# A change to a kernel

A Trainium2 kernel in raw Bass. Each change is traced through the code before it is run; then its result is given, and at the end why.

## The inputs

From the reference program:

~~~python
D_MODEL = 1024
BATCH = 1
SEQ = 2048
DEPTH = 1
DEC_BATCH = 8
DEC_SEQ = 4
PAST_LEN = 8192
PAGE_SIZE = 128
HEAD_DIM = 64
MIX_WIDTH = D_MODEL
ATTN_SCALE = HEAD_DIM ** -0.5
H_A = MIX_WIDTH // 4 // HEAD_DIM
HKV_A = H_A // 2
WIN_A = 128
H_C = MIX_WIDTH // 4 // HEAD_DIM
HKV_C = H_C
C_BRANCHES = ((128, 1), (512, 4), (2048, 16))
WIN_C_MAX = 2048
D_INNER_B = MIX_WIDTH // 2
SSM_HEAD_DIM = 64
H_B = D_INNER_B // SSM_HEAD_DIM
SSM_GROUPS = 2
D_STATE = 128
CONV_K = 4
CONV_DIM = D_INNER_B + 2 * SSM_GROUPS * D_STATE
SSD_CHUNK = 128
D_FF = 4 * D_MODEL
NUM_BUCKETS = 32
REL_MAX_DIST = 2048
BLOCK = 128
EPS = 1e-6
IN_SPLITS = (H_A * HEAD_DIM, HKV_A * HEAD_DIM, HKV_A * HEAD_DIM,
             H_C * HEAD_DIM, HKV_C * HEAD_DIM, HKV_C * HEAD_DIM,
             D_INNER_B, CONV_DIM, H_B)
IN_COLS = sum(IN_SPLITS)
kernel_name = "hymba_swa_ssd_dilated_decoder_step"
~~~

The reference program's inputs, by name, type and shape:

~~~text
x_prompt: float32 [1, 2048, 1024]
x_sample: float32 [8, 4, 1024]
cache_a_k: float32 [1, 8, 128, 2, 64]
cache_a_v: float32 [1, 8, 128, 2, 64]
cache_c_k: float32 [1, 8, 2048, 4, 64]
cache_c_v: float32 [1, 8, 2048, 4, 64]
state_ssm: float32 [1, 8, 8, 64, 128]
state_conv: float32 [1, 8, 3, 1024]
norm_mix_g: float32 [1, 1024]
w_in: float32 [1, 1024, 2824]
a_q_norm_g: float32 [1, 64]
a_k_norm_g: float32 [1, 64]
a_sinks: float32 [1, 4]
c_q_norm_g: float32 [1, 64]
c_k_norm_g: float32 [1, 64]
rel_bias: float32 [32, 8]
conv_w: float32 [1, 4, 1024]
conv_b: float32 [1, 1024]
dt_bias: float32 [1, 8]
a_log: float32 [1, 8]
d_skip: float32 [1, 8]
ssm_norm_g: float32 [1, 512]
w_out: float32 [1, 1024, 1024]
norm_mlp_g: float32 [1, 1024]
w_up: float32 [1, 1024, 4096]
w_down: float32 [1, 4096, 1024]
~~~

## The kernel

This version passes the check below. Parts that the changes do not touch are left out, as marked.

~~~python
from contextlib import ExitStack
import collections
import itertools
import math
import numpy as np
import concourse.bass as bass
from concourse import mybir
from concourse.alu_op_type import AluOpType as ALU
ACT = mybir.ActivationFunctionType
AX = mybir.AxisListType
F32 = mybir.dt.float32
F16 = mybir.dt.float16
BF16 = mybir.dt.bfloat16
P = 128
D = 1024
KT = D // P
SEQ, DEC_N, DEC_T = 2048, 8, 4
NS = DEC_N * DEC_T
TOK = SEQ + NS
NT = SEQ // P
HD = 64
STATE = 128
HB = 8
# ... lines 24 to 28 left out
WS = 64.0
HS = 4.0
EPS = 1e-6
NEG = -1e30
# ... lines 33 to 35 left out
OROW = 264
class Alloc:
    def __init__(self, nc, ctx, stage, before=None):
        self.nc, self.ctx, self.stage, self.before = nc, ctx, stage, before
        self.own = []
        if before is not None:
            ctx.callback(before.release)
    def sb(self, name, shape, dt=F32):
        return self.ctx.enter_context(self.nc.sbuf_tensor(f"{self.stage}_{name}", shape, dt))
    def ps(self, name, shape, dt=F32):
        return self.ctx.enter_context(self.nc.psum_tensor(f"{self.stage}_{name}", shape, dt))
    def sem(self, name):
        self.own.append(self.nc.alloc_semaphore(f"{self.stage}_{name}"))
        return self.own[-1]
    def sems(self, name, n):
        return [self.sem(f"{name}{i}") for i in range(n)]
# ... lines 52 to 66 left out
def tokens(nc, io, before):
    with ExitStack() as ctx:
        a = Alloc(nc, ctx, "tok", before)
        BLOCKS = ((1024, 4, P), (SEQ, 1, NS), (1536, 4, P), (0, 4, P), (512, 4, P))
        NBK, SMP = len(BLOCKS), 1
        NTURN, NPROD, RW, RT = 2, 6, 4, 4
# ... lines 73 to 76 left out
        z_raw = a.sb("z_raw", [P, 2, 8, P])
# ... lines 78 to 92 left out
        ident = a.sb("ident", [P, P])
# ... lines 94 to 112 left out
        squared, logged, rms_ready, turn_done, uh_ready, ul_ready, us_ready = (
            a.sem(s) for s in ("squared", "logged", "rms_ready", "turn_done", "uh_ready", "ul_ready", "us_ready"))
        spread_done, rb_ready, xs_ready, un_ready, xs_out = (
            *(a.sem(s) for s in ("spread_done", "rb_ready", "xs_ready", "un_ready")), a.sems("xs_out", 2))
# ... lines 117 to 162 left out
        tile_no, order, need, last_use = {}, {}, {}, {}
# ... lines 164 to 174 left out
        for kind, n, j, q in units:
# ... lines 176 to 610 left out
def settle(nc, io, before):
    with ExitStack() as ctx:
        a = Alloc(nc, ctx, "settle", before)
        with nc.Block() as block:
            @block.gpsimd
            def _(pool):
# ... lines 617 to 624 stand in the diff
def core(nc, io, before):
    with ExitStack() as ctx:
        a = Alloc(nc, ctx, "core", before)
        with ExitStack() as early:
            early.enter_context(nc.sbuf_tensor("core_pu", [P, 2, 2, KT, BW], F16))
            pu = before.left
            conv_raw = early.enter_context(nc.sbuf_tensor("core_conv_raw", [P, KT, 515], F32))
            col = early.enter_context(nc.sbuf_tensor("core_col", [P, 2, 4, 512], F32))
            cw = early.enter_context(nc.sbuf_tensor("core_cw", [P, KT, 4], F32))
            cb = early.enter_context(nc.sbuf_tensor("core_cb", [P, KT], F32))
            cw_last = early.enter_context(nc.sbuf_tensor("core_cw_last", [P, KT], F32))
            upper_s = early.enter_context(nc.sbuf_tensor("core_upper_s", [NS, NS], F32))
            same_s = early.enter_context(nc.sbuf_tensor("core_same_s", [NS, NS], F32))
# ... lines 638 to 645 stand in the diff
        r_lo = a.sb("r_lo", [P, HF, BW], F16)
        ssum = a.sb("ssum", [P, BW])
# ... lines 648 to 654 stand in the diff
        piece = a.sb("piece", [P, 10 * P])
# ... lines 656 to 661 stand in the diff
        g = a.sb("g", [P, KT])
        eps = a.sb("eps", [P, 1])
        sink = a.sb("sink", [P, 4])
        halo = a.sb("halo", [P, KT, 3])
        dense = [a.ps(f"dense{i}", [P, 512]) for i in range(NDENSE)]
        spare = [a.ps(f"spare{i}", [P, 512]) for i in range(NSPARSE)]
        kept_w = io["kept_w"]
        const_in, ident_in, taps_in, made, mix_in = (a.sem(s) for s in ("const_in", "ident_in", "taps_in", "made", "mix_in"))
        raw_in, ring_in, kept, x_in = a.sems("raw_in", RW), a.sems("ring_in", R), a.sems("kept", R), a.sems("x_in", XR)
        hi_split, lo_split = a.sem("hi_split"), a.sem("lo_split")
        out_done, out_added, out_sq, summed, total_done, total_log, rs_ready = (
            a.sem(s) for s in ("out_done", "out_added", "out_sq", "summed", "total_done", "total_log", "rs_ready"))
        un_ready, uh_ready, ul_ready = a.sem("un_ready"), a.sem("uh_ready"), a.sem("ul_ready")
        up_done, r_ready, r2_ready, rh_ready, rl_ready, down_done, down_added = (
# ... lines 676 to 681 stand in the diff
        v_hi = a.sb("v_hi", [P, RV, 4, HD + 1], F16)
        v_lo = a.sb("v_lo", [P, RV, 4, HD + 1], F16)
        p = a.sb("p", [P, 4, 2 * P])
        p_hi = a.sb("p_hi", [P, 8, P], F16)
# ... lines 686 to 706 left out
        xdt = a.sb("xdt", [P, 512])
        xte = a.sb("xte", [P, 512])
# ... lines 709 to 716 stand in the diff
        m_lo = a.sb("m_lo", [P, 4, P], F16)
        dt_in, dt_step, dt_act, dt_sum, state_out = (a.sem(s) for s in ("dt_in", "dt_step", "dt_act", "dt_sum", "state_out"))
        rows_out, rows_in = a.sem("rows_out"), a.sem("rows_in")
        decay_of = nc.dram_tensor("scratch_decay", (P, P), F32).ap()
        chunk_in, m_out = a.sems("chunk_in", 2), a.sem("m_out")
        x_turned, b_turned, cb_done, b_ready, x_ready, low_ready, grown_ready, seg_ready, dec_ready, mix_ready, c_ready = (
            a.sem(s) for s in ("x_turned", "b_turned", "cb_done", "b_ready", "x_ready", "low_ready", "grown_ready", "seg_ready", "dec_ready",
# ... lines 724 to 751 left out
        KEPT_V, LOW_Q, BIASED, SCORED, TOPPED, SCALED, LOW_P, ADDED, LOW_O = 2, 3, 4, 5, 8, 13, 14, 15, 16
        arrived = list(itertools.accumulate([16 * (4, 2)[i % 2] for i in range(16)] + [16 * (2, 1)[i % 2] for i in range(16)]))
        N_RAW = 72
        js = a.sb("js", [P, 4, OROW])
# ... lines 756 to 770 left out
        ss_in, ss_pe, ss_act, ss_dve, ss_pool, ss_out = (a.sem(s) for s in ("ss_in", "ss_pe", "ss_act", "ss_dve", "ss_pool", "ss_out"))
        SX_PE, SB_PE, SCB_PE, SD_PE, SY_PE, SG_PE, SH_PE = 1, 2, 3, 4, 5, 7, (6, 8, 9, 10)
        SB_ACT, SGROWN, SDEC, SSQ, SLOG, SRMS, SHI = 1, 2, 3, 4, 5, 6, 7
# ... lines 774 to 779 stand in the diff
            a.sem(s) for s in ("col_done", "col_taken", "tap", "conv_done", "silu_done", "conv_out", "halo_set"))
        mix_of = [io[s].rearrange("(k p) t -> p k t", p=P) for s in ("mix_hi", "mix_lo")]
# ... lines 782 to 790 left out
        def tiles_of_block(b):
            out = []
            for kind in range(3):
                for t in range(4):
                    n, before_it, step = (4 * b + t) * P, (4 * b + t - 1) * P, 1
                    if kind == 2:
                        n, before_it, step = b * 512 + t, (b - 1) * 512 + t, 4
# ... lines 798 to 813 left out
        def joins(b):
            out = []
# ... lines 816 to 821 stand in the diff
            for slot in att_slots(0, att_end[0]):
                beside[at].append(slot)
                at += 3
# ... lines 825 to 836 left out
            for n in range(4):
                for i in range(12):
                    for quarter in range(4):
# ... lines 840 to 845 left out
                        if n == 3 and quarter == 3 and i in (9, 10):
                            yield "ahead", i - 9, 0, 0
            yield "silu", 3, 2, 0
            for n in sorted(beside):
                yield from beside[n]
# ... lines 851 to 857 stand in the diff
                    for c in range(4 * b + 4, 4 * b + 8):
                        x1, x2, x3 = scan_parts(c)
# ... lines 860 to 876 left out
                for q in range(4):
# ... lines 878 to 883 stand in the diff
                            yield from next(beside, [])
                            continue
                        if i >= 1:
                            yield "y", b, i - 1, 0
# ... lines 888 to 900 stand in the diff
        order, bank_of, need, last_use = {}, {}, {}, {}
        counts = collections.Counter()
        def claim(key, bank, sem, n):
            if bank in last_use:
                need.setdefault(key, []).append(last_use[bank])
            last_use[bank] = (sem, n)
        for kind, b, i, k in units:
# ... lines 908 to 990 left out
        y_no = {(kind, b, i): n + 1 for n, (kind, b, i) in enumerate((kind, b, i) for kind, b, i, _ in units if kind in ("y", "tail"))}
        y_count = {(b, i): n for n, (b, i) in enumerate((b, i) for kind, b, i, _ in units if kind == "y")}
        def free(eng, *key):
# ... lines 994 to 999 stand in the diff
            kind, b, i = slot_at[q]
            return {"out": i, "up": 8 + i, "down": 40 + i, "col": 72 + (4 + i if i < 8 else i - 8)}[kind]
        def raw_src(q):
# ... lines 1003 to 1007 left out
            rows, c = (i // KT) * HF * P, i % KT
# ... lines 1009 to 1025 left out
        with nc.Block() as block:
            @block.sync
            def _(sp):
# ... lines 1029 to 1174 left out
                def load_biases(kind):
# ... lines 1176 to 1179 left out
                    for hh in range(4):
                        rows = slice(NS * hh, NS * hh + NS)
# ... lines 1182 to 1184 left out
                def load_values(n, j):
# ... lines 1186 to 1189 left out
                    src = io["c_v"][n, :, :].rearrange("k (t c) -> k t c", c=256)[:, :, j * P:(j + 1) * P]
# ... lines 1191 to 1193 left out
                def store_sampled():
                    for tile, dst, ready in ((so_hi, io["mix_hi"], (smp_copied, COPY_O)), (so_lo, io["mix_lo"], (smp_step, LOW_O))):
# ... lines 1196 to 1198 left out
                        sp.dma_start(dst[768:1024, SEQ:TOK].rearrange("(j p) t -> p j t", p=P), tile[:, 2:4, :]).then_inc(smp_out, 16)
                def give(kind, b, i):
                    sp.wait_ge(y_act if i % 2 else y_dve, y_taken[kind, b, i])
                    if kind == "y":
                        s = start(b)
                        n = y_count[b, i]
# ... lines 1205 to 1210 stand in the diff
                        store_o(k - 3)
                    elif kind == "dt" and not b:
# ... lines 1213 to 1279 left out
                for n, unit in enumerate(units):
# ... lines 1281 to 1307 left out
                        sp.wait_ge(conv_done, KT * 4)
                        sp.dma_start(io["p_conv"], halo[:, :, :]).then_inc(conv_out, 16)
# ... lines 1310 to 1315 stand in the diff
                        for j in range(XR):
                            load_x(b + 1, j)
                        load_mix(b + 1)
                    if kind == "out" and i + XR < KT:
# ... lines 1320 to 1332 left out
            def _(pool):
# ... lines 1334 to 1363 left out
                def sampled_scan(part):
# ... lines 1365 to 1371 left out
                    elif part == 1:
                        pool.wait_ge(ss_dve, SSKIP)
                        pool.tensor_tensor(y[:, :, 0:NS], y[:, :, 0:NS], zs[:, 1, :, 0:NS], ALU.mult).then_inc(ss_pool, 1)
                        for n in range(DEC_N):
                            here = state_s[n].rearrange("p (h d) -> p h d", d=HD)
# ... lines 1377 to 1380 left out
                def add_squares(b, i):
                    pool.wait_ge(out_sq, order["out", b, i, len(PIECES[b]) - 1] + 1)
                    if i >= 2:
# ... lines 1384 to 1390 stand in the diff
                        sampled_scan(b)
# ... lines 1392 to 1398 left out
            def _(act):
# ... lines 1400 to 1406 left out
                def take_col(n, i):
                    bank = bank_of["col", n, i]
                    act.wait_ge(col_done, 12 * n + i + 1)
                    if i < KT:
# ... lines 1411 to 1418 left out
                        dst = conv_raw[:, i, 3:515]
                    else:
# ... lines 1421 to 1423 left out
                        dst = col[:, e % 2, i - KT, :]
                    act.activation(dst, bank[:, :], ACT.Copy, scale=1.0 / WS).then_inc(col_taken, 1)
                def silu(n, batch):
# ... lines 1427 to 1431 left out
                    here = col[:, e % 2, :, :]
                    act.activation(here, here, ACT.Silu).then_inc(silu_done, 1)
                    act.preload_act_table_set("natural_log_exp_and_others")
                def out(b, i):
                    for q, off, w in pieces(b):
                        n = order["out", b, i, q]
                        act.wait_ge(out_added, n + 1)
                        if i == 0:
                            if b and q == 0:
                                act.wait_ge(total_done, order["sum", b - 1, 0, len(PIECES[b - 1]) - 1] + 1)
                                act.wait_ge(r2_ready, order["up", b - 1, 31, len(PIECES[b - 1]) - 1] + 1)
                            dst = ssum
                        else:
# ... lines 1445 to 1451 stand in the diff
                        act.wait_ge(total_done, n + 1)
                        act.activation(rs[:, off:off + w], bank_of["sum", b, 0, q][:, 0:w], ACT.Ln, bias=eps[:, :], scale=1.0 / D).then_inc(total_log, 1)
# ... lines 1454 to 1459 stand in the diff
                def up(b, f):
                    for q, off, w in pieces(b):
                        n = order["up", b, f, q]
# ... lines 1463 to 1475 left out
                def attention(first, end, k):
                    if first <= k - 2 < end and att[k - 2][3]:
                        n = k - 2
                        e = real_no[n]
                        for half in range(2):
                            act.wait_ge(p_turned, 2 * e + half + 1)
                            if att[n][4]:
                                src, dst = spare[3 + half][:, :], p_hi[:, 4 * half:4 * half + 4, :].rearrange("p a c -> p (a c)")
                            else:
                                src = spare[3 + half][:, :].rearrange("p (a c) -> p a c", c=P)[:, 1::2, :]
                                dst = p_hi[:, 4 * half + 1:4 * half + 4:2, :]
# ... lines 1487 to 1563 left out
                def sampled(kind, part):
# ... lines 1565 to 1580 left out
                    elif kind == "sx" and part == 2:
                        act.wait_ge(smp_turned, TURN_P)
                        act.activation(pt[:, 0, :, :].rearrange("p s t -> p (s t)"), spare[2][:, :], ACT.Copy)
                        act.activation(pnt[:, 0, :, :], spare[0][0:NS, 0:2 * P].rearrange("p (a c) -> p a c", c=P), ACT.Copy).then_inc(smp_copied, 1)
                    elif kind == "se":
                        act.wait_ge(smp_step, ADDED)
                        act.activation(so_hi[:, :, :], so[:, :, :], ACT.Copy).then_inc(smp_copied, 1)
                def turn(t):
                    act.wait_ge(j_turned, t + 1)
# ... lines 1590 to 1596 stand in the diff
                        split(slot_of[kind, b, i] + AHEAD)
                    if kind == "out":
# ... lines 1599 to 1624 left out
            def _(dve):
                def split(q):
                    if q < len(slot_at) and raw(q):
                        n = raw_no[q]
                        dve.wait_ge(hi_split, n + 1)
                        dve.scalar_tensor_tensor(ring[:, q % R, :, 1, :], w_raw[n % RW], WS, ring[:, q % R, :, 0, :],
                                                 ALU.mult, ALU.subtract).then_inc(lo_split, 1)
# ... lines 1632 to 1638 stand in the diff
                            for j in range(2):
# ... lines 1640 to 1646 stand in the diff
                    dve.wait_ge(rs_ready, b + 1)
                    def low(i):
                        dve.wait_ge(uh_ready, KT * b + i + 1)
                        dve.tensor_tensor(u[:, 1, i, 0:w], r2[:, i % 2, 0:w], u[:, 0, i, 0:w], ALU.subtract).then_inc(ul_ready, 1)
# ... lines 1651 to 1657 left out
                def up(b, f):
# ... lines 1659 to 1667 left out
                def down(b, i):
# ... lines 1669 to 1674 left out
                        dve.scalar_tensor_tensor(here, bank_of["down", b, i, q][:, 0:w], HS * HS / WS, here, ALU.mult, ALU.add).then_inc(down_added, 1)
# ... lines 1676 to 1932 left out
                def sampled(kind, n, j):
# ... lines 1934 to 1967 left out
                    elif kind == "sv":
                        dve.wait_ge(smp_done, 16 + 2 * n + j + 1)
                        for s in range(2):
                            rows = slice(HD * s, HD * s + HD)
# ... lines 1972 to 1975 left out
                    elif kind == "se":
                        dve.wait_ge(smp_turned, SUM_V)
                        dve.wait_ge(smp_taken, 4 * DEC_N)
                        for s in range(2):
                            rows = slice(HD * s, HD * s + HD)
# ... lines 1981 to 1986 left out
                        dve.tensor_tensor(so_lo[:, :, :], so[:, :, :], so_hi[:, :, :], ALU.subtract).then_inc(smp_step, 1)
# ... lines 1988 to 2001 stand in the diff
                    elif kind == "up":
                        up(b, i)
                    elif kind == "down":
# ... lines 2005 to 2024 left out
            def _(pe):
# ... lines 2026 to 2064 left out
                def up(b, f):
                    if f == 0:
                        side = [(0, *piece) for piece in pieces(b)] if len(pieces(b)) == NDENSE else [(j, *pieces(b)[0]) for j in range(NDENSE)]
                        w_of = {j: weights("up", b, j) for j, *_ in side}
                        banks = [begin("up", b, j, q) for j, q, _, _ in side]
# ... lines 2070 to 2078 left out
                    w_s = weights("up", b, f)
# ... lines 2080 to 2084 left out
                def down(b, i):
                    w_s = weights("down", b, i)
                    for q, off, w in pieces(b):
                        bank = begin("down", b, i, q)
                        for j in range(HF):
                            if i % KT == 0:
                                pe.wait_ge(rl_ready, order["up", b, HF * (i // KT) + j, q] + 1)
                            last = thrice(bank[:, 0:w], w_s, j, r_hi[:, j, off:off + w], r_lo[:, j, off:off + w], j == 0, j == HF - 1)
# ... lines 2093 to 2107 stand in the diff
                    e = real_no[n]
                    pe.wait_ge(v_ready, n + 1)
# ... lines 2110 to 2120 left out
                def turn_p(n):
                    prev = att[n][4]
                    pe.wait_ge(p_ready, real_no[n] + 1)
                    for b in range(2):
                        free(pe, "P", n, b)
                        for hh in range(2):
                            for half in ((0, 1) if prev else (1,)):
                                at = (2 * hh + half) * P
# ... lines 2129 to 2340 left out
                def turn(t):
                    pe.wait_ge(j_ready, t + 1)
                    free(pe, "J", t)
# ... lines 2344 to 2350 stand in the diff
                        out(b, i)
                    elif kind == "sum":
# ... lines 2353 to 2374 left out
def build(nc, io):
    io["u"] = nc.dram_tensor("scratch_u", (2, P, KT, SEQ), F16).ap()
    io["kept_w"] = nc.dram_tensor("scratch_kept_w", (84, P, 8 * 2 * P), F16).ap()
    io["xt"] = nc.dram_tensor("scratch_xt", (P, KT, TOK), F32).ap()
    last = None
    for stage in (tokens, settle, core):
        last = stage(nc, io, last)
def bucket(d):
    half = 16
# ... lines 2384 to 2398 left out
    other = np.where(np.eye(NS) > 0, 0.0, NEG)
# ... lines 2400 to 2442 left out
    io = {k: nc.dram_tensor(f"in_{k}", v.shape, mybir.dt.from_np(v.dtype), kind="ExternalInput").ap() for k, v in arrays.items()}
    for k, shape in OUTS.items():
        io[k] = nc.dram_tensor(f"out_{k}", shape, F32, kind="ExternalOutput").ap()
    for k, (shape, dt) in SCRATCH.items():
        io[k] = nc.dram_tensor(f"scratch_{k}", shape, dt).ap()
# ... lines 2448 to 2454 left out
    last, prompt, sample = slice(SEQ - WIN, SEQ), slice(0, SEQ), slice(SEQ, TOK)
# ... lines 2456 to 2464 left out
~~~

## The check

Each version is built for the chip and then run in the instruction-level simulator with its race detector on. The run must end, and the outputs must be finite and agree with the reference within bounds. A version can fail by a data race, a semaphore race, a deadlock, NaN or inf, wrong values, a read of memory that it has not written, or a refusal by the build. The simulator fills memory that was never written with NaN and refuses most reads of bytes that still belong to an earlier tile.

## Change 1, to the kernel above

~~~diff
--- before.py
+++ after.py
@@ -617,8 +617,21 @@
                 a.clear_last(pool)
     a.left = before.left
     return a
-PIECES = (((0, 512),), ((512, 512),), ((1024, 512),), ((1536, 256), (1792, 288)))
+PIECES = (((0, 512),), ((512, 512),), ((1024, 512),), ((1536, 272), (1808, 272)))
 NB = len(PIECES)
+ZB, ZW = NB - 1, 272
+def half_groups():
+    out = [("up", 0)]
+    for q in range(4):
+        out += [("up", g) for g in range(4 * q + 1, min(4 * q + 5, 16))]
+        out += [("down", m) for m in range(4 * q, 4 * q + 4)]
+    return out
+Z = half_groups()
+NZ = len(Z)
+ZSTEPS = 7
+B11, B22, B21, B_1, B_2, B_3, B_4 = range(7)
+S_1, S_2, S_3, S_4 = range(4)
+ZPRODUCTS = ((0, "a11", B11), (1, S_2, B_2), (2, S_3, B_3), (3, S_1, B_1), (0, "a12", B21), (2, "a22", B_4), (3, S_4, B22))
 BW = 544
 HF = 8
 NDENSE, NSPARSE = 2, 6
@@ -638,8 +651,12 @@
             of_seq = early.enter_context(nc.sbuf_tensor("core_of_seq", [NS, DEC_N], F32))
             a_seq = early.enter_context(nc.sbuf_tensor("core_a_seq", [NS, DEC_N, HB], F32))
             decay_s = early.enter_context(nc.sbuf_tensor("core_decay_s", [P, DEC_N, HB], F32))
+        with ExitStack() as early:
+            zq = early.enter_context(nc.sbuf_tensor("core_zq", [P, 2, 8, ZW], F32))
         u = a.sb("u", [P, 2, KT, BW], F16)
         h = a.sb("h", [P, KT, BW])
+        with ExitStack() as early:
+            zr_hi = early.enter_context(nc.sbuf_tensor("core_zr_hi", [P, 7, 5, ZW], F16))
         r = a.sb("r", [P, 2, BW])
         r2 = a.sb("r2", [P, 2, BW])
         r_hi = a.sb("r_hi", [P, HF, BW], F16)
@@ -648,7 +665,11 @@
         rs = a.sb("rs", [P, BW])
         yt = a.sb("yt", [P, 2, 4, P])
         R, RW, AHEAD, XR = 5, 2, 2, 3
+        with ExitStack() as early:
+            zr_lo = early.enter_context(nc.sbuf_tensor("core_zr_lo", [P, 7, 5, ZW], F16))
         ring = a.sb("ring", [P, R, 8, 2, P], F16)
+        with ExitStack() as early:
+            zsum = early.enter_context(nc.sbuf_tensor("core_zsum", [P, 4, 4, P], F32))
         with ExitStack() as early:
             staged = early.enter_context(nc.sbuf_tensor("core_staged", [P, RW, 10 * P], F32))
         w_raw = [staged[:, i, 0:8 * P].rearrange("p (k c) -> p k c", c=P) for i in range(RW)]
@@ -656,6 +677,9 @@
         with ExitStack() as early:
             soft = early.enter_context(nc.sbuf_tensor("core_soft", [P, 10 * P], F32))
         halves = a.sb("halves", [P, 2, 10 * P], F16)
+        with ExitStack() as early:
+            zacc = early.enter_context(nc.sbuf_tensor("core_zacc", [P, 4, ZW], F32))
+            zt = early.enter_context(nc.sbuf_tensor("core_zt", [P, 2, ZW], F32))
         x = a.sb("x", [P, XR, BW])
         ident = a.sb("ident", [P, P])
         ones = a.sb("ones", [P, 256])
@@ -676,6 +700,14 @@
             a.sem(s) for s in ("up_done", "r_ready", "r2_ready", "rh_ready", "rl_ready", "down_done", "down_added"))
         y_done, y_act, y_dve, y_out, ys_out = a.sem("y_done"), a.sem("y_act"), a.sem("y_dve"), a.sems("y_out", 2), a.sem("ys_out")
         RQ, RK, RV, RO = 3, 3, 5, 4
+        state = a.sb("state", [P, 2, 512])
+        y = a.sb("y", [P, 4, P])
+        with ExitStack() as early:
+            h_z = early.enter_context(nc.sbuf_tensor("core_h_z", [P, KT, BW], F32))
+            zu = early.enter_context(nc.sbuf_tensor("core_zu", [P, 2, 7, 4, ZW], F16))
+            zw = early.enter_context(nc.sbuf_tensor("core_zw", [P, 2, 4, 4, 2, P], F16))
+            zplain = early.enter_context(nc.sbuf_tensor("core_zplain", [P, 2, 12, 2, P], F16))
+            zraw = early.enter_context(nc.sbuf_tensor("core_zraw", [P, 2, 8, 2 * P], F32))
         bias = a.sb("bias", [P, 3, 4, 2 * P])
         qkv = a.sb("qkv", [P, RQ, 768])
         qk_t = a.sb("qk_t", [P, RK, 2, 4, P], F16)
@@ -709,8 +741,6 @@
         cb_low = a.sb("cb_low", [P, 2, P])
         dec = a.sb("dec", [P, HB, P])
         grown = a.sb("grown", [P, HB, P])
-        state = a.sb("state", [P, 2, 512])
-        y = a.sb("y", [P, 4, P])
         m = a.sb("m", [P, 4, P])
         rms = a.sb("rms", [P, 2, P])
         m_hi = a.sb("m_hi", [P, 4, P], F16)
@@ -774,6 +804,15 @@
         SX_DVE, SLOW, SSEG, SMIX, SSKIP, SM, SLO, SPICK, SADD = 1, 2, 3, 4, 5, 11, 14, (6, 7, 9, 12), (8, 10, 13, 15)
         SZERO, SC_POOL, SGATE, SFADE = 1, 2, 3, 3
         SS_ALL = 16 * 5
+        zraw_in, zplain_in = a.sems("zraw_in", 2), a.sems("zplain_in", 2)
+        z_done, z_read, z_summed, zw_hi, zw_lo, z_squared, z_mixed, zr_hi_ready, zr_lo_ready = (
+            a.sem(s) for s in ("z_done", "z_read", "z_summed", "zw_hi", "zw_lo", "z_squared", "z_mixed", "zr_hi_ready", "zr_lo_ready"))
+        z_taken = a.sem("z_taken")
+        z_at = {g_: n for n, (kind, g_) in enumerate(Z) if kind == "up"}
+        z_ends = list(itertools.accumulate(5 if kind == "up" else 7 if i < 12 else 10 for kind, i in Z))
+        z_base = [0] + z_ends
+        NORMED, ZMIX = KT * ZB, 4
+        z_first = ssum[:, 0:ZW]
         yt_s = y[0:NS, :, :].rearrange("p k c -> p (k c)")
         pu_in, col_out = a.sems("pu_in", 2), a.sems("col_out", 2)
         col_done, col_taken, tap, conv_done, silu_done, conv_out, halo_set = (
@@ -816,6 +855,24 @@
             for t in range(4 * b, 4 * b + 4):
                 out += [("weigh", t, 0, 0), ("turn", t, 0, 0)]
             return out
+        def to_halves(b):
+            yield "zload", 0, 0, 0
+            for i in range(2):
+                yield "down", b, 3 * KT + i, 0
+            yield "zsum", 0, 0, 0
+            for i in range(KT):
+                yield "out", ZB, i, 0
+                if i == 3:
+                    yield "zsplit", 0, 0, 0
+            yield "zsum", 1, 0, 0
+            yield "down", b, 3 * KT + 2, 0
+            yield "sum", ZB, 0, 0
+            for i in range(3, KT):
+                yield "y", b, i - 3, 0
+                yield "down", b, 3 * KT + i, 0
+                yield "znorm", i - 3, 0, 0
+            for i in range(5, KT):
+                yield "y", b, i, 0
         def plan():
             beside = collections.defaultdict(list)
             at = 2
@@ -851,7 +908,7 @@
             for i in range(KT):
                 yield "out", 0, i, 0
             yield "sum", 0, 0, 0
-            for b in range(NB):
+            for b in range(ZB):
                 beside = iter(())
                 if b + 1 < NB:
                     some = [[s] for s in att_slots(att_end[b + 1], att_end[b + 2])]
@@ -878,6 +935,9 @@
                     for f in range(HF):
                         yield "up", b, HF * q + f, 0
                         yield from next(beside, [])
+                    if b + 1 == ZB and q == 3:
+                        yield from to_halves(b)
+                        continue
                     for i in range(KT):
                         yield "down", b, KT * q + i, 0
                         if q < 3:
@@ -888,13 +948,20 @@
                         if i >= 2 and b + 1 < NB:
                             yield "out", b + 1, i - 2, 0
                 assert not list(beside)
-                if b + 1 < NB:
+                if b + 1 < ZB:
                     yield "out", b + 1, 6, 0
                     yield "y", b, 7, 0
                     yield "out", b + 1, 7, 0
                     yield "sum", b + 1, 0, 0
+            for n in range(NZ - 1):
+                yield "z", n, 0, ZSTEPS
+            for k, (first, end) in enumerate(((0, 2), (2, 4), (4, ZSTEPS))):
+                yield "z", NZ - 1, first, end
+                yield "y", ZB, 2 * k, 0
+                yield "y", ZB, 2 * k + 1, 0
             yield "tail", NB - 1, 0, 0
-            yield "y", NB - 1, 7, 0
+            yield "y", ZB, 6, 0
+            yield "y", ZB, 7, 0
             yield "tail", NB - 1, 1, 0
         units = list(plan())
         slot_of, slot_at, slot_free = {}, [], []
@@ -994,6 +1061,8 @@
             for sem, n in need.get(key, ()):
                 eng.wait_ge(sem, n)
         raw_no = {q: n for n, q in enumerate(q for q in range(len(slot_at)) if slot_at[q][0] != "col" and slot_at[q][1] == 0)}
+        def z_banks(n):
+            return spare[0:4] if n % 2 else [*spare[4:6], *dense]
         def raw(q):
             return q in raw_no
         def home(q):
@@ -1205,6 +1274,25 @@
                         sp.dma_start(io["y"][s:s + 512, i * P:(i + 1) * P].rearrange("(t p) c -> p t c", p=P), yt[:, n % 2, :, :]).then_inc(y_out[n % 2], 16)
                     else:
                         sp.dma_start(io["y"][SEQ:TOK, i * 512:(i + 1) * 512], yt_s[:, :]).then_inc(ys_out, 16)
+                def z_raw(n):
+                    kind, i = Z[n]
+                    if n >= 2:
+                        sp.wait_ge(z_summed, 4 * (n - 1))
+                    if kind == "up":
+                        src = io["w_up"][:, 2 * i * P:(2 * i + 2) * P]
+                    else:
+                        rows, c = i // 4 * HF * P, i % 4 * 2 * P
+                        src = io["w_down"][rows:rows + HF * P, c:c + 2 * P]
+                    sp.dma_start(zraw[:, n % 2, :, :], src.rearrange("(k p) c -> p k c", p=P)).then_inc(zraw_in[n % 2], 16)
+                def z_plain(n):
+                    kind, i = Z[n]
+                    if n >= 2:
+                        sp.wait_ge(z_done, ZSTEPS * (n - 1))
+                    first = 8 + 2 * i if kind == "up" else 40 + i // 4 * KT + i % 4 * 2
+                    sp.dma_start(zplain[:, n % 2, 0:8, :, :].rearrange("p k i c -> p (k i c)"), kept_w[first, :, :]).then_inc(zplain_in[n % 2], 16)
+                    other = kept_w[first + 1, :, :].rearrange("p (k x) -> p k x", x=2 * P)
+                    sp.dma_start(zplain[:, n % 2, 8:12, :, :].rearrange("p k i c -> p k (i c)"),
+                                 other[:, 4:8, :] if kind == "up" else other[:, 1::2, :]).then_inc(zplain_in[n % 2], 16)
                 def finish(unit):
                     kind, b, i, k = unit
                     if kind == "att" and b <= k - 3 < i:
@@ -1310,6 +1398,15 @@
                     elif kind == "col" and (b, i, k) == (2, 0, 1):
                         for j in range(XR):
                             load_x(0, j)
+                    if kind == "zload":
+                        z_raw(0)
+                        z_plain(0)
+                        z_raw(1)
+                    elif kind == "z" and i == 0:
+                        if b + 2 < NZ:
+                            z_raw(b + 2)
+                        if b + 1 < NZ:
+                            z_plain(b + 1)
                     if kind == "up" and i == 0 and b == 1:
                         load_stok()
                     if kind == "up" and i == 31 and b + 1 < NB:
@@ -1384,7 +1481,40 @@
                         pool.wait_ge(summed, (KT - 1) * b + i - 1)
                     w = width(b)
                     pool.tensor_tensor(ssum[:, 0:w], ssum[:, 0:w], r[:, i % 2, 0:w], ALU.add).then_inc(summed, 1)
+                def weight_sums(n):
+                    halves_of = slice(0, 4), slice(4, 8)
+                    if Z[n][0] == "down":
+                        halves_of = slice(0, 8, 2), slice(1, 8, 2)
+                    a11, a12, a21, a22 = (zraw[:, n % 2, k, c:c + P] for c in (0, P) for k in halves_of)
+                    pool.wait_ge(zraw_in[n % 2], 16 * (n // 2 + 1))
+                    if n:
+                        pool.wait_ge(zw_lo, n)
+                    pool.tensor_tensor(zsum[:, S_1, :, :], a21, a22, ALU.add).then_inc(z_summed, 1)
+                    pool.tensor_tensor(zsum[:, S_3, :, :], a11, a21, ALU.subtract).then_inc(z_summed, 1)
+                    pool.wait_ge(z_summed, 4 * n + 1)
+                    pool.tensor_tensor(zsum[:, S_2, :, :], zsum[:, S_1, :, :], a11, ALU.subtract).then_inc(z_summed, 1)
+                    pool.wait_ge(z_summed, 4 * n + 3)
+                    pool.tensor_tensor(zsum[:, S_4, :, :], a12, zsum[:, S_2, :, :], ALU.subtract).then_inc(z_summed, 1)
+                def mix_halves(e):
+                    b12, b11, b22, b21, m1, m2, m3, m4 = (zq[:, e % 2, i, :] for i in range(8))
+                    pool.tensor_tensor(m1, b12, b11, ALU.subtract).then_inc(z_mixed, 1)
+                    pool.tensor_tensor(m3, b22, b12, ALU.subtract).then_inc(z_mixed, 1)
+                    pool.wait_ge(z_mixed, ZMIX * e + 1)
+                    pool.tensor_tensor(m2, b22, m1, ALU.subtract).then_inc(z_mixed, 1)
+                    pool.wait_ge(z_mixed, ZMIX * e + 3)
+                    pool.tensor_tensor(m4, b21, m2, ALU.subtract).then_inc(z_mixed, 1)
                 for kind, b, i, k in units:
+                    if kind == "zsum":
+                        weight_sums(b)
+                    elif kind == "znorm" and b < 4:
+                        pool.wait_ge(un_ready, NORMED + 2 * b + 2)
+                        mix_halves(b)
+                    elif kind == "z" and k == ZSTEPS:
+                        if b + 2 < NZ:
+                            weight_sums(b + 2)
+                        if Z[b][0] == "up":
+                            pool.wait_ge(z_squared, 2 * Z[b][1] + 2)
+                            mix_halves(4 + Z[b][1])
                     if kind == "att" and k < i:
                         split_v(k)
                     elif kind == "sscan":
@@ -1445,7 +1575,7 @@
                             if q == 0 and i >= 3:
                                 act.wait_ge(summed, (KT - 1) * b + i - 2)
                             dst = r[:, i % 2, :]
-                        act.activation(dst[:, off:off + w], h[:, i, off:off + w], ACT.Square).then_inc(out_sq, 1)
+                        act.activation(dst[:, off:off + w], (h_z if b == ZB else h)[:, i, off:off + w], ACT.Square).then_inc(out_sq, 1)
                 def norm(b):
                     for q, off, w in pieces(b):
                         n = order["sum", b, 0, q]
@@ -1454,6 +1584,8 @@
                     act.wait_ge(total_log, order["sum", b, 0, len(PIECES[b]) - 1] + 1)
                     w = width(b)
                     act.activation(rs[:, 0:w], rs[:, 0:w], ACT.Exp, scale=-0.5).then_inc(rs_ready, 1)
+                    if b == ZB:
+                        return
                     for i in range(KT):
                         act.wait_ge(un_ready, KT * b + i + 1)
                         act.activation(u[:, 0, i, 0:w], r2[:, i % 2, 0:w], ACT.Copy).then_inc(uh_ready, 1)
@@ -1590,7 +1722,46 @@
                     if t:
                         act.wait_ge(j_out, 64 * t)
                     act.activation(j_hi[:, :, :], spare[2][:, :].rearrange("p (a c) -> p a c", c=P), ACT.Copy).then_inc(jh_ready, 1)
+                def z_weights(n):
+                    act.wait_ge(z_summed, 4 * n + 4)
+                    if n >= 2:
+                        act.wait_ge(z_done, ZSTEPS * (n - 1))
+                    act.activation(zw[:, n % 2, :, :, 0, :].rearrange("p s k c -> p (s k) c"), zsum[:, :, :, :].rearrange("p s k c -> p (s k) c"),
+                                   ACT.Copy, scale=WS).then_inc(zw_hi, 1)
+                def z_normed(j):
+                    act.wait_ge(z_mixed, ZMIX * (j + 1))
+                    act.activation(zu[:, 0, :, j, :], zq[:, j % 2, 1:8, :], ACT.Copy).then_inc(uh_ready, 1)
+                def z_high(g_):
+                    act.wait_ge(z_mixed, ZMIX * (g_ + 5))
+                    act.activation(zr_hi[:, :, g_ % 5, :], zq[:, g_ % 2, 1:8, :], ACT.Copy, scale=1.0 / (WS * HS) ** 2).then_inc(zr_hi_ready, 1)
+                def z_take(n, g_, step):
+                    act.wait_ge(z_done, ZSTEPS * n + step + 1)
+                    if step == 0:
+                        if g_:
+                            act.wait_ge(z_read, z_base[z_at[g_ - 1]] + 1)
+                        act.activation(z_first, z_banks(n)[0][:, 0:ZW], ACT.Copy).then_inc(z_taken, 1)
+                    else:
+                        if g_ >= 2:
+                            act.wait_ge(zr_lo_ready, g_ - 1)
+                        act.activation(zq[:, g_ % 2, 1, :], z_banks(n)[0][:, 0:ZW], ACT.Copy).then_inc(z_taken, 1)
+                def z_group(n, first, end):
+                    kind, i = Z[n]
+                    if first == 0:
+                        if kind == "up":
+                            z_take(n, i, 0)
+                        if n and Z[n - 1][0] == "up":
+                            z_high(Z[n - 1][1])
+                        if n + 1 < NZ:
+                            z_weights(n + 1)
+                        if kind == "up":
+                            z_take(n, i, 4)
                 for kind, b, i, k in units:
+                    if kind == "zsplit":
+                        z_weights(b)
+                    elif kind == "znorm" and b:
+                        z_normed(b - 1)
+                    elif kind == "z":
+                        z_group(b, i, k)
                     if kind == "ahead":
                         split(slot_of["out", 0, b])
                     if kind in ("out", "up", "down"):
@@ -1632,7 +1803,7 @@
                 def out(b, i):
                     for q, off, w in pieces(b):
                         n = order["out", b, i, q]
-                        if b:
+                        if 0 < b < ZB:
                             dve.wait_ge(y_done, y_no["y", b - 1, i])
                         if b == i == 0:
                             dve.wait_ge(conv_done, KT * 4)
@@ -1640,7 +1811,7 @@
                                 dve.wait_ge(col_out[j], 16 * 6)
                         dve.wait_ge(x_in[(KT * b + i) % XR], 16 * ((KT * b + i) // XR + 1))
                         dve.wait_ge(out_done, n + 1)
-                        dve.scalar_tensor_tensor(h[:, i, off:off + w], bank_of["out", b, i, q][:, 0:w], 1.0 / WS, x[:, (KT * b + i) % XR, off:off + w],
+                        dve.scalar_tensor_tensor((h_z if b == ZB else h)[:, i, off:off + w], bank_of["out", b, i, q][:, 0:w], 1.0 / WS, x[:, (KT * b + i) % XR, off:off + w],
                                                  ALU.mult, ALU.add).then_inc(out_added, 1)
                 def norm(b):
                     w = width(b)
@@ -1988,14 +2159,111 @@
                 def turn(t):
                     dve.wait_ge(jh_ready, t + 1)
                     dve.tensor_tensor(j_lo[:, :, :], spare[2][:, :].rearrange("p (a c) -> p a c", c=P), j_hi[:, :, :], ALU.subtract).then_inc(jl_ready, 1)
+                def z_weights(n):
+                    dve.wait_ge(zw_hi, n + 1)
+                    hi, lo = (zw[:, n % 2, :, :, part, :].rearrange("p s k c -> p (s k) c") for part in range(2))
+                    dve.scalar_tensor_tensor(lo, zsum[:, :, :, :].rearrange("p s k c -> p (s k) c"), WS, hi, ALU.mult, ALU.subtract).then_inc(zw_lo, 1)
+                def z_norm(j):
+                    if j < 4:
+                        if j == 0:
+                            dve.wait_ge(rs_ready, ZB + 1)
+                        else:
+                            dve.wait_ge(ul_ready, NORMED + j - 1)
+                        for k in range(2):
+                            i = j + 4 * k
+                            dve.scalar_tensor_tensor(zq[:, j % 2, 2 * k:2 * k + 2, :], h_z[:, i, :].rearrange("p (t w) -> p t w", w=ZW), g[:, i:i + 1],
+                                                     rs[:, :].rearrange("p (t w) -> p t w", w=ZW), ALU.mult, ALU.mult).then_inc(un_ready, 1)
+                    if j:
+                        dve.wait_ge(uh_ready, NORMED + j)
+                        dve.tensor_tensor(zu[:, 1, :, j - 1, :], zq[:, (j - 1) % 2, 1:8, :], zu[:, 0, :, j - 1, :], ALU.subtract).then_inc(ul_ready, 1)
+                def z_low(g_):
+                    dve.wait_ge(zr_hi_ready, g_ + 1)
+                    dve.scalar_tensor_tensor(zr_lo[:, :, g_ % 5, :], zq[:, g_ % 2, 1:8, :], 1.0 / (WS * HS) ** 2, zr_hi[:, :, g_ % 5, :],
+                                             ALU.mult, ALU.subtract).then_inc(zr_lo_ready, 1)
+                def z_up(n, g_, step):
+                    banks = [bank[:, 0:ZW] for bank in z_banks(n)]
+                    c12, _, c22, c21 = (zq[:, g_ % 2, k, :] for k in range(4))
+                    dve.wait_ge(z_done, ZSTEPS * n + step + 1)
+                    if step == 1:
+                        if n:
+                            dve.wait_ge(z_read, z_base[n])
+                        dve.wait_ge(z_taken, 2 * g_ + 1)
+                        dve.tensor_tensor(zt[:, 0, :], z_first, banks[1], ALU.add).then_inc(z_read, 1)
+                    elif step == 2:
+                        dve.wait_ge(z_read, z_base[n] + 1)
+                        dve.tensor_tensor(zt[:, 1, :], zt[:, 0, :], banks[2], ALU.add).then_inc(z_read, 1)
+                    elif step == 3:
+                        dve.wait_ge(z_read, z_base[n] + 2)
+                        dve.wait_ge(ul_ready, NORMED + 4)
+                        if g_ >= 2:
+                            dve.wait_ge(zr_lo_ready, g_ - 1)
+                        dve.tensor_tensor(c22, zt[:, 1, :], banks[3], ALU.add).then_inc(z_read, 1)
+                    elif step == 5:
+                        dve.tensor_tensor(c21, zt[:, 1, :], banks[2], ALU.add).then_inc(z_read, 1)
+                    elif step == 6:
+                        dve.tensor_tensor(c12, zt[:, 0, :], banks[3], ALU.add).then_inc(z_read, 1)
+                        dve.wait_ge(z_taken, 2 * g_ + 2)
+                        dve.wait_ge(z_read, z_ends[n])
+                        rest = zq[:, g_ % 2, 1:4, :]
+                        dve.scalar_tensor_tensor(rest, rest, 0.0, rest, ALU.max, ALU.mult).then_inc(z_squared, 1)
+                        dve.scalar_tensor_tensor(c12, c12, 0.0, c12, ALU.max, ALU.mult).then_inc(z_squared, 1)
+                def z_down(n, i, step):
+                    banks = [bank[:, 0:ZW] for bank in z_banks(n)]
+                    first, second = slice(0, ZW), slice(ZW, 2 * ZW)
+                    c1, c2 = i % 4 * 2, i % 4 * 2 + 1
+                    last = i >= 12
+                    own = zacc[:, i % 4, :]
+                    count = z_base[n] + step
+                    dve.wait_ge(z_done, ZSTEPS * n + step + 1)
+                    if step == 0:
+                        dve.wait_ge(z_read, z_base[n])
+                        if i < 4:
+                            dve.tensor_scalar(own, banks[0], HS * HS / WS, None, ALU.mult).then_inc(z_read, 1)
+                        else:
+                            dve.scalar_tensor_tensor(own, banks[0], HS * HS / WS, own, ALU.mult, ALU.add).then_inc(z_read, 1)
+                        return
+                    if step == 1:
+                        dve.wait_ge(z_read, count)
+                        dve.scalar_tensor_tensor(own, banks[1], HS * HS / WS, own, ALU.mult, ALU.add).then_inc(z_read, 1)
+                        return
+                    bank, c, rows = ((2, c2, first), (3, c2, first), (0, c1, second), (2, c2, second), (3, c1, first))[step - 2]
+                    here = h_z[:, c, rows]
+                    if last and step >= 4:
+                        count += 1 if step < 6 else 2
+                    if step == 3:
+                        dve.wait_ge(z_read, count)
+                    dve.scalar_tensor_tensor(here, banks[bank], HS * HS / WS, here, ALU.mult, ALU.add).then_inc(z_read, 1)
+                    if last and step in (3, 5, 6):
+                        dve.wait_ge(z_read, count + 1)
+                        dve.tensor_tensor(here, here, own, ALU.add).then_inc(z_read, 1)
+                def z_group(n, steps):
+                    kind, i = Z[n]
+                    for step in steps:
+                        if step == 0 and kind == "down" and Z[n - 1] == ("up", i + 3):
+                            z_low(i + 3)
+                        if kind == "down":
+                            z_down(n, i, step)
+                        elif step not in (0, 4):
+                            z_up(n, i, step)
+                        if step == 3:
+                            if n and Z[n - 1][0] == "up" and not (kind == "down" and Z[n - 1] == ("up", i + 3)):
+                                z_low(Z[n - 1][1])
+                            if n + 1 < NZ:
+                                z_weights(n + 1)
                 for kind, b, i, k in units:
+                    if kind == "zsplit":
+                        z_weights(b)
+                    elif kind == "znorm":
+                        z_norm(b)
+                    elif kind == "z":
+                        z_group(b, range(i, k))
                     if kind == "ahead":
                         split(slot_of["out", 0, b])
                     if kind in ("out", "up", "down"):
                         split(slot_of[kind, b, i] + AHEAD)
                     if kind == "out":
                         out(b, i)
-                    elif kind == "sum":
+                    elif kind == "sum" and b < ZB:
                         norm(b)
                     elif kind == "col" and k == 3 and i < KT:
                         conv(b, i)
@@ -2093,15 +2361,18 @@
                         last.then_inc(down_done, 1)
                 def turn_y(b, i):
                     bank = begin("y", b, i, 0)
-                    pe.wait_ge(down_added, order["down", b, 3 * KT + i, len(PIECES[b]) - 1] + 1)
+                    if b == ZB:
+                        pe.wait_ge(z_read, z_ends[max(NZ - 4 + i // 2, NZ - 2)])
+                    else:
+                        pe.wait_ge(down_added, order["down", b, 3 * KT + i, len(PIECES[b]) - 1] + 1)
                     for t in range(4):
-                        last = pe.transpose(bank[:, t * P:(t + 1) * P], h[:, i, t * P:(t + 1) * P], ident[:, :])
+                        last = pe.transpose(bank[:, t * P:(t + 1) * P], (h_z if b == ZB else h)[:, i, t * P:(t + 1) * P], ident[:, :])
                     last.then_inc(y_done, 1)
                 def tail(b, half):
                     bank = begin("tail", b, half, 0)
-                    pe.wait_ge(down_added, order["down", b, 3 * KT + 4 * half + 3, len(PIECES[b]) - 1] + 1)
+                    pe.wait_ge(z_read, z_ends[NZ - 3 + 2 * half])
                     for kk in range(4):
-                        last = pe.transpose(bank[0:NS, kk * P:(kk + 1) * P], h[:, 4 * half + kk, 512:BW], ident[:, :])
+                        last = pe.transpose(bank[0:NS, kk * P:(kk + 1) * P], h_z[:, 4 * half + kk, 512:BW], ident[:, :])
                     last.then_inc(y_done, 1)
                 def give_values(n):
                     kind, _, _, _, prev = att[n]
@@ -2344,7 +2615,60 @@
                     for kk in range(4):
                         last = pe.transpose(spare[2][:, kk * P:(kk + 1) * P], jt[:, kk // 2, (kk % 2) * P:(kk % 2 + 1) * P], ident[:, :])
                     last.then_inc(j_turned, 1)
+                def z_operand(n, which, j):
+                    kind, _ = Z[n]
+                    if which == "a11":
+                        return zplain[:, n % 2, j if kind == "up" else 2 * j, :, :]
+                    if which == "a12":
+                        return zplain[:, n % 2, 4 + j if kind == "up" else 2 * j + 1, :, :]
+                    if which == "a22":
+                        return zplain[:, n % 2, 8 + j, :, :]
+                    return zw[:, n % 2, which, j, :, :]
+                def z_part(n, step, js):
+                    kind, i = Z[n]
+                    bank, which, right = ZPRODUCTS[step]
+                    out_ = z_banks(n)[bank][:, 0:ZW]
+                    for j in js:
+                        if kind == "up":
+                            hi, lo = zu[:, 0, right, j, :], zu[:, 1, right, j, :]
+                        else:
+                            at = (i // 4 * 4 + j) % 5
+                            hi, lo = zr_hi[:, right, at, :], zr_lo[:, right, at, :]
+                        w_s = z_operand(n, which, j)
+                        for k, (part, moving) in enumerate(((0, hi), (0, lo), (1, hi))):
+                            last = pe.matmul(out_, w_s[:, part, :], moving, start=step < 4 and j == 0 and k == 0, stop=j == 3 and k == 2, skip_group_check=True)
+                    if 3 in js:
+                        last.then_inc(z_done, 1)
+                def z_group(n, first, end):
+                    kind, i = Z[n]
+                    if first == 0:
+                        pe.wait_ge(zplain_in[n % 2], 32 * (n // 2 + 1))
+                        pe.wait_ge(zw_lo, n + 1)
+                        if n >= 2:
+                            pe.wait_ge(z_read, z_ends[n - 2])
+                            if Z[n - 2][0] == "up":
+                                pe.wait_ge(z_taken, 2 * Z[n - 2][1] + 2)
+                        by_row = n == 0 or kind == "down" and Z[n - 1] == ("up", i + 3)
+                        if by_row:
+                            for js in ((0, 1), (2,), (3,)):
+                                if kind == "up":
+                                    pe.wait_ge(ul_ready, NORMED + js[-1] + 1)
+                                else:
+                                    pe.wait_ge(zr_lo_ready, i // 4 * 4 + js[-1] + 1)
+                                for step in range(4):
+                                    z_part(n, step, js)
+                            first = 4
+                        elif kind == "down":
+                            pe.wait_ge(zr_lo_ready, i // 4 * 4 + 4)
+                    for step in range(first, end):
+                        if step == 4 and kind == "up":
+                            pe.wait_ge(z_taken, 2 * i + 1)
+                        elif step >= 4:
+                            pe.wait_ge(z_read, z_base[n] + (1, 2, 3)[step - 4] + (kind == "down" and step > 4))
+                        z_part(n, step, range(4))
                 for kind, b, i, k in units:
+                    if kind == "z":
+                        z_group(b, i, k)
                     if kind == "col":
                         channels(b, i, k)
                     elif kind == "out":
~~~

### Trace

1. The hunks, in order.
- `PIECES[3]` becomes (1536,272),(1808,272). New tables are `Z`, `ZPRODUCTS`, the B and S indices, and `ZSTEPS = 7`.
- `early` overlays: `zq` over `u`, `zr_hi` over `r`.., `zr_lo` over `ring`, `zsum` over `staged`, `zacc` and `zt` over `x`.
- `state` and `y` move forward. `h_z`, `zu`, `zw`, `zplain`, `zraw` overlay from `bias` onward.
- New semaphores, `z_base`, `z_ends`, and `z_first` inside `ssum`.
- Plan: `to_halves`, then "z" units; `z_banks` picks four banks by parity.
- sync loads `zraw` and `zplain`. Pool forms weight sums and half mixes. ScalarE casts. VectorE combines. TensorE runs seven products. `turn_y` and `tail` read `h_z`.

2. Overlay sizes. `zq` is 2*8*272*4 = 17408 B, and `u` is 2*8*544*2 = 17408 B. `zr_hi` is 7*5*272*2 = 19040 B, over `r` 4352, `r2` 4352, `r_hi` 8704 and the first 1632 B of `r_lo`. `zr_lo` takes 19040 of `ring`'s 20480. `zsum` takes 8192 of `staged`'s 10240. `zacc` plus `zt` take 4352+2176 = 6528, exactly `x`. `h_z` to `zraw` take 17408+30464+16384+12288+16384 = 92928 B. Several declarations under that last overlay are left out, so its total cannot be formed.

3. Is `u` still read when `zq` is first written? `z_norm(0)` waits `rs_ready, ZB + 1`, which follows the sum and out matmuls of block 3. By the Trainium skill's TensorE page, matmuls complete in program order, so block 2's up and block 3's out reads are over. `zr_hi` is first written by `z_high(0)`, behind `z_take(1, 1, 0)`, whose wait is `z_done` >= 8. Every block-2 down matmul precedes that. `zr_lo` follows `zr_hi_ready`. These close.

4. Half mixes. `zq` slots are b12, b11, b22, b21, m1..m4. m1 = b12-b11, m3 = b22-b12, m2 = b22-m1 (wait 4e+1), m4 = b21-m2 (wait 4e+3). `zq[:, 1:8]` gives indices b11 0, b22 1, b21 2, m1..m4 3..6, matching `B11, B22, B21, B_1..B_4`. Slot 0 holds the first 272 tokens, so column "2" is `first` and column "1" is `second`. For j=2, `z_norm` waits `ul_ready` >= 25, so slot 0's readers are finished. Closes.

5. Weight sums: S1 = a21+a22, S3 = a11-a21, S2 = S1-a11, S4 = a12-S2. For up, the row halves are k 0..3 and 4..7. For down they are the even and odd k, as up group g yields feature blocks 2g and 2g+1. `z_plain` takes `other[:, 4:8]` or `other[:, 1::2]` for a22, which agrees. `kept_w` rows are 8+2i (8..38) and 40+8(i//4)+2(i%4), with the next row beside each. Closes.

6. Counters. Up increments `z_read` at steps 1, 2, 3, 5, 6: five. Down has seven, or ten when i >= 12 (extra adds at 3, 5, 6). `z_ends` says 5, 7, 10. TensorE's up step 5 waits base+2, so bank 2 was read at step 2; step 6 waits base+3, so bank 3 was read. Down waits are base+1, +3, +4, after reads 0, 2, 3. Closes.

7. Can the engines lock? For middle n, Pool at unit n-1 forms sums n+1 after `zw_lo` >= n+1, which VectorE gives in group n-1 step 3. ScalarE in group n takes step 0, runs `z_high`, then needs `z_summed` >= 4n+8 from that Pool unit. sync issued `z_raw(n+1)` at unit n-1 on `z_summed` >= 4n. First trip: zsum 0, zsplit, zsum 1 follow one another, and `zw_lo` reaches 1. Last trip: the guards `b + 2 < NZ` and `b + 1 < NZ` stop the loads, and `n + 1 < NZ` stops `z_weights`. No cycle appears.

8. `zr_*` has five rows. Up groups run 0..4, down 0..3, up 5..8. `z_high(5)` reuses row 0 behind `z_take` of the next group, after down 0..3 have read it. Down 12 follows up 15 and uses `by_row`, with `z_low(15)` at step 0. Closes.

9. What do the banks contain? Name P1 = a11·b11, P6 = S2·m2, P7 = S3·m3, P5 = S1·m1. Steps 0 to 3 put these in banks 0, 1, 2, 3 with `start=step < 4 and ...`. Steps 4, 5, 6 carry no start: bank 0 becomes P1+a12·b21, bank 2 becomes P7+a22·m4, bank 3 becomes P5+S4·b22. The Trainium skill's PSUM page says a matmul without `first_mm` accumulates where the bit is set, and VectorE reads do not clear it. Each group's four results sit in four separate banks, so no other start intervenes.

10. Required results: c11 = P1+a12·b21; c22 = P1+P6+P7+P5; c21 = P1+P6+P7+a22·m4; c12 = P1+P6+P5+S4·b22. Expansion check of c21: P1+P6 = a11·b11+S2·m2, plus (a11-a21)(b22-b12) plus a22(b21-m2) reduces to a21·b11+a22·b21. Correct as an identity.

11. Trace `z_down`. `own` = P1+P6 after steps 0 and 1, summed over quarters. c22 gets bank 2 (P7), then bank 3 (P5), plus `own`. c1 second gets bank 0. c2 second gets bank 2 (P7+a22·m4) plus `own`. c1 first gets bank 3 (P5+S4·b22) plus `own`. All four match step 10.

12. Trace `z_up`. Step 1: `zt[:, 0]` = P1+P6. Step 2: `zt[:, 1] = zt[:, 0] + banks[2]` = P1+P6+P7. Step 3: c22 = `zt[:, 1]` + P5, correct. Step 6: c12 = `zt[:, 0]` + bank 3, correct. Step 5 is `dve.tensor_tensor(c21, zt[:, 1, :], banks[2], ALU.add)`. That is P1+P6+P7 plus P7+a22·m4. Is P7 cancelled anywhere? Bank 2 was not restarted (step 9), and no later line subtracts it. So c21 carries P7 = (a11-a21)(b22-b12) twice.

13. Size of the error. P7 is a 512-term product of weight and activation differences, comparable with the up result. It enters feature block 2g+1 for tokens 1808..2079 in all 16 up groups, is squared after the maximum, and feeds every down group. It is finite. The scale 1/(WS*HS)^2 removes WS² and leaves 1/HS², so nothing suppresses it.

14. Remaining places. `turn_y` for i=6 waits `z_ends[NZ-1]`, and `tail` half 0 waits `z_ends[NZ-3]`, covering channels 0..3. `z_raw(0)` overwrites attention and scan bytes with no wait of its own. It relies on sync's earlier waits in `load_mix` and in the stores, whose lines are left out, so it stays unproved either way.

15. The certain fault is step 12, met on every schedule. The unproved point is the ordering before `zraw`'s first load. The waits that are printed cover the other overlays and counters. The forecast is a run that ends with finite outputs differing from the reference in the last 272 columns, those of the final prompt tokens and the sampled tokens.

Verdict before the run: it gives wrong values (chance of passing: 5 in 100).

### Result

The version failed with a data race.

~~~text
PsumBankConflict: PSUM bank conflict (core 0): PE WRITE(core_dense1) and the earlier DVE READ(core_dense1) both use PSUM bank 1, partitions 0-31, and nothing orders them: the earlier instruction is DVE instruction #2643 and engine PE is only synchronized with DVE instructions through #2641.
Prior Instruction I-13274 : DVE TensorCopy wait:S[core_y_out0]>=176 out=[dt.float32@core_yt_set:[[1024, 128], [1, 512]]] in=[dt.float32@core_dense1_set:[[512, 128], [1, 512]]]  update:S[core_y_dve]++1
Current Instruction I-28184 :  PE Matmult out=[dt.float32@core_dense1_set:[[512, 128], [1, 272]]] in=[dt.float16@core_zu_set+3264:[[15232, 128], [1, 272]], dt.float16@core_zw_set:[[8192, 128], [1, 128]]] start_tensor_calc=True stop_tensor_calc=False tile_size=(128, 128) tile_position=(0, 0) 
~~~

## Trying a fix

The TensorE write to `core_dense1` is step 3 of group 0: `zu` offset 3264 is `B_1`, j 0, and `zw` offset 0 is `S_1`. The earlier VectorE copy waits `core_y_out0` >= 176, which fits output 22, `("y", 2, 6)`. `to_halves` yields it after the last `znorm`, so the `ul_ready` wait does not cover it, and `z_part` takes its banks without `begin`. ScalarE's copy of `("y", 2, 7)` is equally unordered. Group 0 must wait for both copy streams: four even and four odd outputs in each of `ZB` blocks, 12 on each semaphore. One wait before group 0 also protects later groups. Separately, trace step 12 found `c21` counting bank 2's first product twice; `zt[:, 0, :]` is the needed addend.

~~~diff
--- before.py
+++ after.py
@@ -2200,5 +2200,5 @@
                         dve.tensor_tensor(c22, zt[:, 1, :], banks[3], ALU.add).then_inc(z_read, 1)
                     elif step == 5:
-                        dve.tensor_tensor(c21, zt[:, 1, :], banks[2], ALU.add).then_inc(z_read, 1)
+                        dve.tensor_tensor(c21, zt[:, 0, :], banks[2], ALU.add).then_inc(z_read, 1)
                     elif step == 6:
                         dve.tensor_tensor(c12, zt[:, 0, :], banks[3], ALU.add).then_inc(z_read, 1)
@@ -2643,4 +2643,7 @@
                     kind, i = Z[n]
                     if first == 0:
+                        if n == 0:
+                            pe.wait_ge(y_dve, 4 * ZB)
+                            pe.wait_ge(y_act, 4 * ZB)
                         pe.wait_ge(zplain_in[n % 2], 32 * (n // 2 + 1))
                         pe.wait_ge(zw_lo, n + 1)
~~~

Both copies precede group 0 in unit order, and their transposes are already issued, so the waits should end and order every block-2 output read before the new bank writes. The `c21` edit gives P1+P6+P7+a22·m4 and leaves the `z_read` counts unchanged. The count 12 on `y_act` rests on one increment per ScalarE copy, in likely but left-out lines; a lower total would deadlock. Later bank use by the last outputs and tails, and the error bounds, remain open. Chance of passing: 77 in 100.

The patched version passed the check.

The run confirms that the two waits order the y copies before group 0, and that 12 on `y_act`, which rested on left-out ScalarE lines, can be reached. The patched version was not run on a chip. The waits cure the race. They give up any overlap of those copies with group 0 matmuls in other banks. The `c21` edit had no run of its own, so its share in the pass is not proven.

## Why change 1 failed

The deciding rule is in the Trainium skill's PSUM page: a TensorE write and a VectorE or ScalarE read of one bank and quadrant need ordering, whatever the operands wait for. The printed `up`, `down` and `turn_y` take their banks through `begin`, and `free` waits for the last use that `claim` had noted. That `begin` calls `free` is inferred, since its body is left out. On a chip an overlap raises `PSUM_COLLISION`, and a matmul that lands first overwrites unread y values. Harm is possible (not run).

The trace in hindsight. Step 6 is true for the reuse of a bank inside one z group, but it looked at no reader from before the z groups. Step 9 listed group banks without asking who read them before group 0, and step 15 then said that the printed waits "cover the other overlays and counters", which is false for the y counters and group 0. Its forecast of a run that ends was false too. No step compared `z_banks` with the earlier y reads.

The printed code shows it: `dense` and `spare` hold 2 + 6 banks, and groups 0 and 1 use all eight, so whatever bank y uses is taken by z.

Step 12 was right about a second fault. The patched version has `zt[:, 0, :]` there and so lacks it. Its numerical effect was not run alone: the race stopped the first run, and the patch mended both faults together.

To carry over. When new matmuls take PSUM banks outside the kernel's claim bookkeeping, find the last reader of each bank before the first new write and the wait that counts that read. A wait on an operand releases the destination bank only where the increment it counts is itself ordered after that last read.
